# A change to a kernel

A Trainium2 kernel in Tile. Each change is traced through the code before it is run; then its result is given, and at the end why.

## The inputs

From the reference program:

~~~python
D_MODEL = 1024
BATCH = 1
SEQ = 512
DEPTH = 1
DEC_BATCH = 8
DEC_SEQ = 8
PAST_LEN = 2048
PAGE_SIZE = 128
D_CONV = D_MODEL
CONV_WIDTH = 3
HEAD_DIM = 64
N_HEADS = D_MODEL // HEAD_DIM
N_KV_HEADS = 4
GROUP = N_HEADS // N_KV_HEADS
WINDOW = 128
BLOCK = WINDOW
D_FF = 2816
Q_WIDTH = N_HEADS * HEAD_DIM
KV_WIDTH = N_KV_HEADS * HEAD_DIM
IN_WIDTH = 3 * D_CONV + Q_WIDTH + 2 * KV_WIDTH + 2 * D_MODEL
RMS_EPS = 1e-6
NEG_INF = -1e30
kernel_name = 'hybrid_conv_swa_sink_convffn_adaln_step'
_drawn_inputs = setup_inputs
def setup_inputs(seed: int = 0) -> dict:
    key = jax.random.key(seed)
    ks = jax.random.split(key, 24)
    f32 = jnp.float32
    def nrm(k, shape, scale=1.0):
        return jax.random.normal(k, shape, f32) * scale
    buf_len = min(WINDOW, PAST_LEN)
    return {
        'x_prompt': nrm(ks[0], (BATCH, SEQ, D_MODEL)),
        'x_sample': nrm(ks[1], (DEC_BATCH, DEC_SEQ, D_MODEL)),
        'c_prompt': nrm(ks[2], (BATCH, D_MODEL)),
        'c_sample': nrm(ks[3], (DEC_BATCH, D_MODEL)),
        'state_conv': nrm(ks[4], (DEPTH, DEC_BATCH, CONV_WIDTH - 1, D_CONV)),
        'cache_k_win': nrm(ks[5], (DEPTH, DEC_BATCH, buf_len, N_KV_HEADS, HEAD_DIM)),
        'cache_v_win': nrm(ks[6], (DEPTH, DEC_BATCH, buf_len, N_KV_HEADS, HEAD_DIM)),
        'state_ffn_conv': nrm(ks[7], (DEPTH, DEC_BATCH, CONV_WIDTH - 1, D_FF)),
        'norm1_g': 1.0 + nrm(ks[8], (DEPTH, D_MODEL), 0.01),
        'norm2_g': 1.0 + nrm(ks[9], (DEPTH, D_MODEL), 0.01),
        'w_ada': nrm(ks[10], (DEPTH, D_MODEL, 6 * D_MODEL), 0.3 * D_MODEL ** -0.5),
        'b_ada': nrm(ks[11], (DEPTH, 6 * D_MODEL), 0.01),
        'w_in': nrm(ks[12], (DEPTH, D_MODEL, IN_WIDTH), D_MODEL ** -0.5),
        'conv_w': nrm(ks[13], (DEPTH, CONV_WIDTH, D_CONV), CONV_WIDTH ** -0.5),
        'w_conv_out': nrm(ks[14], (DEPTH, D_CONV, D_MODEL), D_CONV ** -0.5),
        'attn_sinks': nrm(ks[15], (DEPTH, N_HEADS)),
        'w_attn_out': nrm(ks[16], (DEPTH, Q_WIDTH, D_MODEL), Q_WIDTH ** -0.5),
        'w_mix_out': nrm(ks[17], (DEPTH, D_MODEL, D_MODEL), D_MODEL ** -0.5),
        'w_up': nrm(ks[18], (DEPTH, D_MODEL, 2 * D_FF), D_MODEL ** -0.5),
        'ffn_conv_w': nrm(ks[19], (DEPTH, CONV_WIDTH, D_FF), CONV_WIDTH ** -0.5),
        'w_down': nrm(ks[20], (DEPTH, D_FF, D_MODEL), D_FF ** -0.5),
        'final_g': 1.0 + nrm(ks[21], (D_MODEL,), 0.01),
    }
def setup_inputs(seed=0):
    import zlib
    import numpy as np
    out = dict(_drawn_inputs(seed))
    spreads = {}
    factors = {'norm1_g': 11.233,
     'norm2_g': 180.612,
     'b_ada': 2.934,
     'attn_sinks': 200.0,
     'final_g': 160.653,
     'state_conv': 8.0,
     'state_ffn_conv': 5.763,
     'w_attn_out': 6.271}
    for name, (base, spread) in spreads.items():
        noise = np.random.default_rng([zlib.crc32(name.encode()), seed]).standard_normal(out[name].shape)
        drawn = base * np.exp(spread * noise) if base else spread * noise
        out[name] = __import__('jax').numpy.asarray(drawn.astype(out[name].dtype))
    for name, factor in factors.items():
        out[name] = (out[name] * factor).astype(out[name].dtype)
    return out
~~~

## The kernel

This version passes the check below. Parts that the changes do not touch are left out, as marked.

~~~python
from contextlib import ExitStack
import numpy as np
import concourse.bass as bass
import concourse.tile as tile
from concourse import mybir
from concourse._compat import with_exitstack
from concourse.masks import make_identity
F32 = mybir.dt.float32
F32R = mybir.dt.float32r
AF = mybir.ActivationFunctionType
ALU = mybir.AluOpType
AX = mybir.AxisListType
P = 128
D = 1024
NK = D // P
# ... lines 16 to 18 left out
GRP = [(0, 256), (256, 576)]
NKV = 4
HD = 64
# ... lines 22 to 25 left out
LATE = 2
# ... lines 27 to 51 left out
        at = CNS + q * 2 * P
# ... lines 53 to 61 left out
def step_kernel(ctx: ExitStack, tc: tile.TileContext, ins: dict, outs: list):
# ... lines 63 to 72 left out
    pa = ctx.enter_context(tc.tile_pool(name="pa", bufs=4, space=PSUM))
# ... lines 74 to 76 left out
    def slot(s, dt=F32, shape=None):
        return ap_.tile(shape or [P, NT], dt, tag="a", name=nm(s))
    def mmps():
        return pm.tile([P, 1024], F32, tag="mm", name=nm("mm"))
    def aux():
        return pa.tile([P, 512], F32, tag="aux", name=nm("aux"))
    pinned = []
# ... lines 84 to 121 left out
    def split_w_slots(raw):
        nk = raw.shape[1]
        parts = []
# ... lines 125 to 134 left out
        act.activation(lo, hi.bitcast(F32), AF.Copy, scale=-1.0)
# ... lines 136 to 155 left out
    def kstep(dst, w, xs, k, groups=(0, 1)):
        hi, lo = w
        xh, xl = xs[k]
        first, last = k == 0, k == len(xs) - 1
# ... lines 160 to 165 left out
        ps = mmps()
# ... lines 167 to 170 left out
    def product_g(w, xs, g, bank=None, between=None):
        a = aux() if bank is None else bank
        dst = a[:, : GRP[g][1] - GRP[g][0]]
        for k in range(len(xs)):
            kstep({g: dst}, w, xs, k, (g,))
            if between is not None and k == between[0]:
                between[1]()
        return dst
# ... lines 179 to 250 left out
    class RawOperands:
# ... lines 252 to 258 left out
        def sums(self):
# ... lines 260 to 263 left out
            dve.tensor_tensor(out=t[:, b], in0=r1[:, b], in1=t[:, a], op=ALU.add)
        def first(self):
            a, b = slice(0, HT), slice(HT, NT)
            self.x0 = slot("xh", F32R), slot("xl", F32R)
            act.activation(self.x0[0], self.r0, AF.Copy)
            self.put("x00", self.x0, a)
            self.put("n3", self.x0, b)
        def first_low(self):
            a, b = slice(0, HT), slice(HT, NT)
            self.low(self.x0, self.r0)
            dve.tensor_tensor(out=self.r0[:, a], in0=self.r1[:, a], in1=self.t[:, b], op=ALU.subtract)
        def second(self):
            a, b = slice(0, HT), slice(HT, NT)
            self.tt = slot("th", F32R), slot("tl", F32R)
            act.activation(self.tt[0], self.t, AF.Copy)
            self.put("n1", self.tt, a)
            self.put("t2", self.tt, b)
        def second_low(self):
            self.low(self.tt, self.t)
        def third(self):
            a, b, made = slice(0, HT), slice(HT, NT), self.made
            self.x1 = slot("xh", F32R), slot("xl", F32R)
            act.activation(self.x1[0], self.r1, AF.Copy)
# ... lines 287 to 293 left out
            act.activation(self.n4[0], self.r0[:, a], AF.Copy)
# ... lines 295 to 298 left out
    def pair_weights(ra, rb, moved=""):
        c0, c1 = slice(0, 4), slice(4, 8)
        w = {}
        def add(out, x, y):
            dve.tensor_tensor(out=out, in0=x, in1=y, op=ALU.add)
        def tiles():
            return [wp.tile([P, NK, P], F32R, tag=t, name=nm(t), bufs=S_BUFS) for t in ("whi", "wlo")]
        def high(name, src, get):
            w[name] = hi, lo = get()
            act.activation(hi, src, AF.Copy)
        def low(name, src):
            hi, lo = w[name]
            if name in moved:
                act.activation(lo, hi.bitcast(F32), AF.Copy, scale=-1.0)
                pool.dma_start(lo.bitcast(F32), src, accum_op=ALU.add)
# ... lines 314 to 317 left out
        def sums1():
            w["raw"] = slot("s3", shape=[P, 4, P])
            add(w["raw"], ra[:, c0], rb[:, c0])
            add(rb[:, c0], rb[:, c0], rb[:, c1])
        def sums2():
            add(ra[:, c0], ra[:, c0], rb[:, c0])
            add(ra[:, c1], ra[:, c1], ra[:, c0])
# ... lines 325 to 339 left out
    def pair_product(w, x, steps, out_a0, out_a1, out_b0, out_b1):
        X, Z = (aux()[:, :HT] for _ in range(2))
        Y = halves(mmps())[1][:, :HT]
        p5 = slot("p5")[:, :HT]
        def part(bank, wn, xn_, more=True):
            (hi, lo), xs = w[wn], x[xn_]
            for k in range(4):
                xh, xl = xs[k]
                passes = (hi(k), xh), (hi(k), xl), (lo(k), xh)
                for n, (wt, xx) in enumerate(passes):
                    matmul(
                        bank, wt, xx, start=not more and k + n == 0, stop=k + n == 5,
                        skip_group_check=more,
                    )
                tick(0.5)
        def minus(out, src):
            act.activation(out, src, AF.Copy, scale=-1.0)
        parts = [
# ... lines 358 to 362 left out
            (Z, "s4", "x11", lambda: out_a1(Z, p5, ALU.add)),
# ... lines 364 to 367 left out
        for at, (bank, wn, xn_, after) in enumerate(parts):
# ... lines 369 to 375 left out
    def load(dst, src):
        return tc.keep_in_program_order(nc.sync.dma_start(dst, src))
# ... lines 378 to 388 left out
    def x_load(i):
        hv = []
        for hh in range(2):
            t = slot("x", shape=[P, 512])
            cs = slice(hh * 512, hh * 512 + 512)
# ... lines 394 to 397 left out
            hv.append(t)
        xs_tok.append(hv)
# ... lines 400 to 403 left out
    def ada1_load(j):
        w = [[], []]
        for y in range(4):
            for x in range(2):
# ... lines 408 to 411 left out
                w[x].append(t)
        aw.append(w)
# ... lines 414 to 427 left out
    early.append(wide_load(K0, 1))
# ... lines 429 to 441 left out
    xTt = [wp.tile([P, 4, NT], F32, tag="oh", name=nm("xT"), bufs=2) for _ in range(2)]
    xT = [xTt[k // 4][:, k % 4, :] for k in range(NK)]
    def rows_rsqrt(out, src, n=P):
        dve.tensor_scalar(
            out=out, in0=src, scalar1=1.0 / D, scalar2=EPS, op0=ALU.mult, op1=ALU.add
# ... lines 447 to 455 left out
    def turn_in(i, hh):
        n = P if i < 4 else 64
        a = aux()
# ... lines 459 to 468 left out
    def turn_c():
        a = aux()
# ... lines 471 to 473 left out
        a = aux()
        transpose(a[:, :88], par, ident[:88, :88])
        dve.tensor_copy(out=parT, in_=a[:, :88])
    def factors(i0, i1):
        r = rs[:, i0:i1]
        dve.tensor_tensor(out=r, in0=part[:, 0, i0:i1], in1=part[:, 1, i0:i1], op=ALU.add)
        rows_rsqrt(r, r)
    def spread(dst, r, rows):
        matmul(
            dst, r.to_broadcast([P, P]), ident[:, rows[0] : rows[1]], start=True, stop=True
        )
    def spread_group(r, g, rows=(64, P)):
        a = aux()
# ... lines 487 to 493 left out
    def affine(out, sc_blk, g_col, n):
        dve.scalar_tensor_tensor(
# ... lines 496 to 499 left out
            op0=ALU.add,
            op1=ALU.mult,
# ... lines 502 to 504 left out
    def ada1_step(j):
        if j not in ada1_ps:
            ada1_ps[j] = aux()
# ... lines 508 to 517 left out
    def ada1_turn(j, row):
        a = aux()
        for e in range(2):
            transpose(a[:, e * P : e * P + P], row[:, e * P : e * P + P], ident)
        src = a[:, :256].rearrange("p (e y x r) -> p y x e r", e=2, y=2, x=2)[:, :, :, :, 0:9]
        k = slice(2 * j, 2 * j + 2)
        out = modT[:, 0:16, :].rearrange("p (x k) r -> p x k r", x=2)[:, :, k, :]
        bias = parT[:, 0:16].rearrange("p (x k) -> p x k", x=2)[:, :, k]
        dve.tensor_tensor(
            out=out, in0=src[:, 0], in1=bias.unsqueeze(3).to_broadcast([P, 2, 2, 9]), op=ALU.add
        )
        dve.tensor_tensor(out=out, in0=out, in1=src[:, 1], op=ALU.add)
        affine(A1[:, k, :], 8 + 2 * j, 48 + 2 * j, 2)
    def normed(k):
        xn.append(slot("xn"))
        dve.tensor_tensor(out=xn[k], in0=xT[k], in1=R, op=ALU.mult)
    def h_parts(k):
# ... lines 535 to 537 left out
        pool.tensor_tensor(out=d, in0=d, in1=bc(A[:, 1:9]), op=ALU.mult)
        pool.tensor_tensor(out=d, in0=d, in1=bc(B[:, 1:9]), op=ALU.add)
        act.activation(pv(hi), pv(t), AF.Identity, scale=A[:, 0:1], bias=B[:, 0:1])
        done = act.activation(sv(hi), sv(t), AF.Copy).ins
        dve.tensor_scalar(
            out=pv(t), in0=pv(t), scalar1=A[:, 0:1], scalar2=B[:, 0:1], op0=ALU.mult, op1=ALU.add
        )
        h.append((hi, lo))
# ... lines 546 to 550 left out
    def first_step(js, k):
        xh, xl = h[k]
        parts = [(j, wk[j][n](k), xh) for j in js for n in (0, 1)]
        parts += [(j, wk[j][0](k), xl) for j in js]
        for n, (j, wt, x) in enumerate(parts):
            for g, (c0, c1) in enumerate(GRP):
# ... lines 557 to 560 left out
    wk_parts = [
        [wp.tile([P, NK, P], F32R, tag=tag, name=nm(tag), bufs=S_BUFS) for tag in ("whi", "wlo")]
        for _ in range(3)
    ]
    wk = [((lambda k, x=x: x[0][:, k, :]), (lambda k, x=x: x[1][:, k, :])) for x in wk_parts]
    def early_high(w, x, k0=0, k1=4):
        c, m = slice(4 * x + k0, 4 * x + k1), slice(w * P, w * P + P)
        src = early_q[:, c, :] if w == 2 else early[x][:, k0:k1, m]
        hi, lo = wk_parts[w]
        hi, lo = hi[:, c, :], lo[:, c, :]
        act.activation(hi, src, AF.Copy)
# ... lines 572 to 574 left out
    def keep_warm(bank, n):
        for _ in range(n):
# ... lines 577 to 591 left out
    warm = aux()
# ... lines 593 to 605 left out
    kps = [halves(mmps()) for _ in range(2)]
# ... lines 607 to 612 left out
    kps.append([aux()[:, :256], aux()[:, :320]])
# ... lines 614 to 635 left out
    pinned.clear()
    xT_dram = dp.tile([2, P, 4, NT], F32, name="xT_dram")
    for x in range(2):
        for y in range(2):
            c = slice(2 * y, 2 * y + 2)
            tc.keep_in_program_order(nc.gpsimd.dma_start(xT_dram[x, :, c], xTt[x][:, c]))
    kT = []
    for j in (2, 0, 1):
        t = slot("kT")
        for x, (c0, c1) in zip(kps[j], GRP):
            nc.scalar.activation(t[:, c0:c1], x, AF.Copy, scale=HD**-0.5 if j == 2 else 1.0)
        kT.append(t)
# ... lines 648 to 656 left out
    with tc.issue_after(last_load.ins):
        raws = []
        for kk in range(2):
            raws.append(wide_load(4352, kk))
    for raw in raws:
# ... lines 662 to 665 left out
        wv.append((hi, lo))
    st_conv = state_load(ins["state_conv"], NK)
    V = [slot("V", shape=[P, 2, 256]) for _ in range(3)]
    def vt(i):
        return V[i // 2][:, i % 2, :]
    def tok_cols(t, i):
        at = i * P if i < 4 else NT - P
        return t[:, at : at + P]
    for i in range(5):
        ps = aux()
# ... lines 676 to 681 left out
        nc.scalar.copy(vt(i), ps[:, :256])
    nvs = nv_s[0].rearrange("b w h d -> b w (h d)")
    nks = nk_s[0].rearrange("b w h d -> b w (h d)")
    nc.gpsimd.dma_start(nv_p[0, 0].rearrange("w h d -> w (h d)"), vt(3))
    nc.gpsimd.dma_start(nvs[:, 120:128, :], vt(4)[64:128, :])
    for i in (3, 4):
        a = aux()
# ... lines 689 to 696 left out
    HALF = (slice(0, 64), slice(64, 128))
    KS, QS, ready = {}, {}, {}
    qS = slot("qS", shape=[P, 2, 2, 4, 2, 2, 8])
    qX = slot("qX", shape=[P, 2, 2, 4, 2, 8])
    def key_parts(hd):
        mine, other = HALF[hd % 2], HALF[1 - hd % 2]
        kh, kl = slot("kh", F32R, [P, 512]), slot("kl", F32R, [P, 512])
        split(kh[mine], kl[mine], pv(kT[hd // 2])[mine])
        for x in (kh, kl):
            nc.gpsimd.dma_start(x[other].bitcast(F32), x[mine].bitcast(F32))
        KS[hd] = kh, kl
    def queries(t, ps=None):
        scale = HD**-0.5 if ps is None else 1.0
        if ps is None:
            ps = product(weights(kpm(w_in, Q0 + t * P), NK), h)
        low = slot("low", F32R, [P, 512])
        hd, g2 = t // 2, t % 2
        qq = [slot("q", F32R, [P, 512]) for _ in range(2)]
        for par in range(2):
            nc.scalar.activation(qq[par][HALF[par]], pv(ps)[HALF[par]], AF.Copy, scale=scale)
        for par in range(2):
            q, mine, other = qq[par], HALF[par], HALF[1 - par]
            nc.vector.scalar_tensor_tensor(
                out=low[mine], in0=pv(ps)[mine], scalar=scale, in1=q[mine].bitcast(F32),
                op0=ALU.mult, op1=ALU.subtract,
            )
            nc.gpsimd.dma_start(q[other].bitcast(F32), low[mine].bitcast(F32))
            QS[4 * hd + 2 * g2 + par] = q
            ready[hd] = ticks[0] + Q_TICKS
            dst = qS[:, hd // 2, :, :, par, g2, :] if par == hd % 2 else qX[:, hd // 2, :, :, g2, :]
            nc.vector.tensor_scalar(
                out=dst[mine], in0=sv(ps)[mine].rearrange("p (q b t) -> p q b t", q=2, b=4),
                scalar1=scale, scalar2=None, op0=ALU.mult,
            )
        if g2 == 1:
            par = 1 - hd % 2
            for q in range(2):
                nc.gpsimd.dma_start(
                    qS[HALF[1 - par], hd // 2, q, :, par, :, :].rearrange("p b g t -> p b (g t)"),
                    qX[HALF[par], hd // 2, q].rearrange("p b g t -> p b (g t)"),
# ... lines 737 to 746 left out
    nd = con[:, 0:256]
# ... lines 748 to 753 left out
    nc.vector.tensor_scalar(out=nsnk, in0=snk, scalar1=-1.0, scalar2=None, op0=ALU.mult)
    snks = cp.tile([P, 4], F32, tag="snks", name="snks")
    sel = cp.tile([P, 4, 4], F32, tag="sel", name="sel")
    nc.vector.tensor_tensor(
# ... lines 758 to 760 left out
        op=ALU.mult,
# ... lines 762 to 764 left out
    nc.vector.tensor_scalar(out=nsnks, in0=snks, scalar1=-1.0, scalar2=None, op0=ALU.mult)
    par2 = cp.tile([74, P], F32, tag="par2", name="par2")
    for dst, src in (
        (par2[:66], ins["ffn_conv_w"].rearrange("o a (r c) -> (o a r) c", c=P)),
        (par2[66:], ins["final_g"].rearrange("(r c) -> r c", c=P)),
    ):
        with tc.issue_after(h_ready[0]):
            tc.keep_in_program_order(nc.gpsimd.dma_start(dst, src))
    par2T = cp.tile([P, 74], F32, tag="par2T", name="par2T")
    def state_in(rows, nm_, n):
        t = cp.tile([P, 16 * n], F32, tag=nm_, name=nm_)
        ps = aux()
# ... lines 777 to 781 left out
    pinned.append(pe)
    ot = [wp.tile([P, 4, NT], F32, tag="oh", name=nm("o"), bufs=2) for _ in range(2)]
    def softmax(s, n, sinks, nsinks, w):
# ... lines 785 to 797 left out
        nc.vector.tensor_tensor(out=es, in0=sinks, in1=nmx, op=ALU.add)
        nc.scalar.activation(es, es, AF.Exp)
        nc.vector.tensor_tensor(out=den, in0=den, in1=es, op=ALU.add)
        nc.vector.reciprocal(out=den, in_=den)
        for x in range(n):
            nc.vector.tensor_scalar(
                out=s[x // 2][:, x % 2, :w], in0=s[x // 2][:, x % 2, :w],
                scalar1=den[:, x : x + 1], scalar2=None, op0=ALU.mult,
            )
    caches = {}
    def cache_load(q):
        caches[q] = []
        for x in (2 * q, 2 * q + 1):
            for src in ("cache_k_win", "cache_v_win"):
# ... lines 812 to 815 left out
                caches[q].append(t)
    def decode_scores(q, s, cV):
        kTc = []
        for raw, v in (caches[q][:2], caches[q][2:]):
            cV.append(v)
            a = aux()
# ... lines 822 to 827 left out
            kTc.append(t)
            yield False
        s += [slot("s", shape=[P, 2, 256]) for _ in range(2)]
        S = [aux() for _ in range(2)]
        for j in range(2):
            at = j * 256
            lhs = qS[:, j, q].rearrange("p b x g t -> p (b x g t)")
            for b in range(4):
                for hf in range(2):
                    matmul(
                        S[hf][32 * b : 32 * b + 32, at : at + P],
                        lhs[HALF[hf], 32 * b : 32 * b + 32],
                        kTc[b // 2][HALF[hf], b % 2, j, :],
                        start=True, stop=True,
                    )
            for hf in range(2):
                matmul(
                    S[hf][:, at + P : at + 2 * P], lhs[HALF[hf]], tok_cols(kT[j][HALF[hf]], 4),
                    start=True, stop=True,
                )
            for hf in range(2):
                hd = 2 * j + hf
                nc.vector.scalar_tensor_tensor(
                    out=s[j][:, hf, :], in0=nds[:, q, :], scalar=slo[:, hd : hd + 1],
                    in1=S[hf][:, at : at + 256], op0=ALU.mult, op1=ALU.add,
                )
            yield False
        softmax(s, 4, snks, nsnks, 256)
        yield False
    def decode_values(q, s, cV):
        pt = []
        for kt in range(2):
            a = aux()
            for hd in range(4):
                transpose(
                    a[:, hd * P : hd * P + P], s[hd // 2][:, hd % 2, kt * P : kt * P + P], ident
                )
            t = slot("pt", shape=[P, 512])
            nc.scalar.copy(t, a)
            pt.append(t)
            yield False
        yield False
# ... lines 870 to 887 stand in the diff
                )
                nc.scalar.copy(
                    oX[HALF[hf]].rearrange("p g (b t) -> p g b t", b=4), src[:, 1 - hf]
                )
                nc.sync.dma_start(dst[HALF[1 - hf]], oX[HALF[hf]])
            yield False
    def prompt_scores(hd, i):
        w = 256 if i else P
# ... lines 896 to 914 stand in the diff
        pts = []
        for kt in range(2 if i else 1):
            a = aux()
            for par in range(2):
                for x in range(2):
                    at = (2 * par + x) * P
                    transpose(
                        a[:, at : at + P], ss[x][:, par, kt * P : kt * P + P], ident
                    )
            t = slot("pt", shape=[P, 512])
            nc.scalar.copy(t, a)
            pts.append(t)
        return pts
    def prompt_values(hd, i, pts):
        nkt = len(pts)
        O = aux()
        for n in range(2 * nkt):
            kt, par = n // 2, n % 2
            done = nc.tensor.matmul(
                O[HALF[par], :256],
                vt(i - nkt + 1 + kt)[:, hd * 64 : hd * 64 + 64],
# ... lines 936 to 940 left out
        nc.scalar.copy(
            ot[hd // 2][:, 2 * (hd % 2) : 2 * (hd % 2) + 2, i * P : i * P + P],
            O[:, :256].rearrange("p (g c) -> p g c", g=2),
        )
    def attention():
        units = [(hd, i) for hd in range(4) for i in range(4)]
        s, pts = {}, {}
        for n in range(len(units) + 3):
            if n in CACHE_AT:
                cache_load(CACHE_AT.index(n))
            if n < len(units):
                hd, i = units[n]
                while 4 * hd + 3 not in QS or ticks[0] < ready[hd]:
                    yield False
                s[n] = prompt_scores(hd, i)
# ... lines 956 to 962 left out
        before = None
        for n in range(3):
# ... lines 965 to 967 left out
            if before is not None:
# ... lines 969 to 977 left out
    def conv(u, w0, w1, w2, st):
        nc.gpsimd.tensor_copy(out=b10(u)[:, :, 0:2], in_=st)
        y = slot("y", shape=[P, 594])
        act.activation(y[:, :592], u[:, 0:592], AF.Copy, scale=w0)
        conv_taps(y, u, w1, w2)
        return y
    def conv_taps(y, u, w1, w2):
        for at, w in ((1, w1), (2, w2)):
            dve.scalar_tensor_tensor(
                out=y[:, :592], in0=u[:, at : at + 592], scalar=w, in1=y[:, :592],
                op0=ALU.mult, op1=ALU.add,
            )
    def conv_times(ps, y):
        t = slot("cy")
        dve.tensor_tensor(out=pv(t), in0=pv(ps), in1=pv(y), op=ALU.mult)
        dve.tensor_tensor(out=b8(sv(t)), in0=b8(sv(ps)), in1=b10(y)[:, :, 0:8], op=ALU.mult)
# ... lines 994 to 1000 left out
    def state_out(n, dst_p, dst_s):
        a = aux()
        t = slot("so", shape=[P, 512])
        parts = [(0, 2 * n, dst_p, 0)]
        parts += [(2 * n + r0, min(P, 16 * n - r0), dst_s, r0) for r0 in range(0, 16 * n, P)]
        for x, (c0, c, dst, r0) in enumerate(parts):
            transpose(a[:c, x * P : x * P + P], sto[:, c0 : c0 + c], ident)
        for x, (c0, c, dst, r0) in enumerate(parts):
            nc.scalar.copy(t[:c, x * P : x * P + P], a[:c, x * P : x * P + P])
            rows = dst.rearrange("o b r (m c) -> (o b r m) c", c=P)
            nc.gpsimd.dma_start(rows[r0 : r0 + c], t[:c, x * P : x * P + P])
    def side_by_side(ps, ks, cols):
        order = [(k, j) for k in reversed(ks) for j in (3, 0, 1, 2)]
        for n, (k, j) in enumerate(order):
# ... lines 1015 to 1020 left out
    def modulation(c0):
        ps = aux()
        cols = [[None] * 4 for _ in range(NK)]
# ... lines 1024 to 1036 left out
        t = aux()
# ... lines 1038 to 1041 left out
        nc.vector.tensor_tensor(
# ... lines 1043 to 1048 left out
            op=ALU.add,
# ... lines 1050 to 1063 left out
    class Job:
# ... lines 1065 to 1069 left out
        def prepare(self, moved="", late=False):
            self.w, t = pair_weights(*self.raws, moved=moved)
            order = {0: "sums1 ah al", 1: "bh bl", 3: "dh dl sums2", 4: "ch", 5: "cl"}
            if late:
                order = {0: "sums1", 1: "ah al", 2: "bh bl", 3: "dh dl sums2", 4: "ch", 5: "cl"}
            return {at: [t[n] for n in names.split()] for at, names in order.items()}
    def joined(*parts):
        out = {}
        for part in parts:
            for at, fs in part.items():
                out.setdefault(at, []).extend(fs)
        return {at: (lambda fs=fs: [f() for f in fs]) for at, fs in out.items()}
    def branch_outs(m):
        ts, ys = [slot("g") for _ in range(2)], ycv[m : m + 2]
        def first_half(e, ps):
            dve.tensor_tensor(out=ts[e][:, :HT], in0=ps, in1=ys[e][:, :HT], op=ALU.mult)
        def second_half(e, x, y, op):
            t, v = ts[e], ys[e]
            dve.tensor_tensor(out=t[:, HT:], in0=x, in1=y, op=op)
            dve.tensor_tensor(out=t[:, HT:512], in0=t[:, HT:512], in1=v[:, HT:512], op=ALU.mult)
            nc.gpsimd.tensor_tensor(out=b8(sv(t)), in0=b8(sv(t)), in1=b10(v)[:, :, 0:8], op=ALU.mult)
        gcv.extend(ts)
# ... lines 1092 to 1095 left out
    def gate_outs(x, m):
        ta, tb = (slot("sg") for _ in range(2))
# ... lines 1098 to 1104 left out
        def b0(ps):
            sigmoid(tb[:, :HT], ps)
            sigmoid(ta[:, HT:], ta[:, HT:])
            for e, t in enumerate((ta, tb)):
# ... lines 1109 to 1121 left out
    ya, w_next, raw_ao, o, late = [], {}, {}, [], []
    def conv_outs(m):
        gs = [gate(0, m + e) for e in range(2)]
        ts = [slot("ya") for _ in range(2)]
        ya.extend(ts)
        late.extend(
            lambda t=t, g=g: dve.tensor_tensor(out=t, in0=t, in1=g, op=ALU.mult) for t, g in zip(ts, gs)
# ... lines 1129 to 1141 left out
    for m in range(NK):
        if m in (5, 6):
            src, dst = ((ins["cache_k_win"], nks), (ins["cache_v_win"], nvs))[m - 5]
            tc.keep_in_program_order(
                nc.gpsimd.dma_start(
                    dst[:, 0:120, :].rearrange("b (x w) c -> b x (w c)", x=2),
# ... lines 1148 to 1159 left out
        ps = product(w, h)
        if m == 0:
            stT = state_in(st_conv, "stT", NK)
        if m == 1:
            a = aux()
# ... lines 1165 to 1171 left out
        if m == NK - 1:
            jobs[0].load()
            pinned += [pe, act, dve]
# ... lines 1175 to 1178 left out
        ps = product(w, h)
        u = padded()
        dve.tensor_tensor(out=u[:, 2:514], in0=pv(ps), in1=pv(c_sb), op=ALU.mult)
        dve.tensor_tensor(
            out=b10(u)[:, :, 2:10], in0=b8(sv(ps)), in1=b8(sv(c_sb)), op=ALU.mult
        )
        keep_state(u, m, NK)
        def taps(u=u, m=m):
            ycv.append(
# ... lines 1188 to 1192 left out
    def g_at(kp, name):
        def f():
            while len(gp) <= kp:
                gp.append(RawOperands(gcv[len(gp)], gcv[len(gp) + 4], made_g))
# ... lines 1197 to 1212 left out
    for n, at in plan.items():
        jobs[n].after = {p: g_list(names) for p, names in at.items()}
    n_conv = len(jobs) - 4
    for n in range(4):
        if n:
            jobs[n_conv + n].before = {
                1: [lambda n=n: late[2 * n - 2]()], 2: [lambda n=n: late[2 * n - 1]()],
# ... lines 1220 to 1225 left out
    def part_o(n):
        for k in range(len(o), n):
            o.append(split_slot(ot[k // 4][:, k % 4, :], "o"))
    for n, job in enumerate(jobs):
# ... lines 1230 to 1243 left out
    turn = [0, 4, 1, 5, 2, 6, 3, 7]
    gb = {m: gate(1, m) for m in turn[:2]}
    mix_jobs = [Job(wmx, m * P, made_m, lambda m=m: mix_outs(m)) for m in (1, 3)]
    for n, m in enumerate(turn):
        if n + 2 < NK:
            w_next[n + 2] = split_w(raw_ao.pop(n + 2))
        if n + 3 < NK:
            raw_ao[n + 3] = load_w(kpm(wao, turn[n + 3] * P), NK)
        if n == NK - 2:
            w_mix0 = weights(kpm(wmx, 0), NK)
        ps = product(w_next.pop(n), o)
        if n == 0:
            for f in late[-2:]:
                f()
        if n == 3:
            pinned.clear()
# ... lines 1260 to 1264 left out
        if n + 2 < NK:
            gb[turn[n + 2]] = gate(1, turn[n + 2])
        dve.tensor_tensor(out=t, in0=ps, in1=t, op=ALU.mult)
        dve.tensor_tensor(out=t, in0=t, in1=ya[m], op=ALU.add)
# ... lines 1269 to 1283 left out
    def residual(ps, xt, blk, c0=0, c1=NT):
        p1 = min(c1, 512)
        dve.scalar_tensor_tensor(
            out=xt[:, c0:p1], in0=ps[:, : p1 - c0], scalar=modT[:, blk, 0:1], in1=xt[:, c0:p1],
            op0=ALU.mult, op1=ALU.add,
        )
        if c1 > 512:
            t = sp.tile([P, 64], F32, tag="rt", name=nm("rt"))
            dve.tensor_tensor(
                out=b8(t), in0=b8(ps[:, p1 - c0 :]), in1=bc(modT[:, blk, 1:9]), op=ALU.mult
            )
            dve.tensor_tensor(out=sv(xt), in0=sv(xt), in1=t, op=ALU.add)
    acc = slot("acc")
    def squares(xt, m, c0=0, c1=NT):
        if m == 0:
            return act.activation(acc[:, c0:c1], xt[:, c0:c1], AF.Square)
        sq = slot("sq")
        done = act.activation(sq[:, c0:c1], xt[:, c0:c1], AF.Square)
        dve.tensor_tensor(
            out=acc[:, c0:c1], in0=acc[:, c0:c1], in1=sq[:, c0:c1], op=ALU.add
# ... lines 1304 to 1307 left out
    x1t = [wp.tile([P, 4, NT], F32, tag="oh", name=nm("x1"), bufs=2) for _ in range(2)]
# ... lines 1309 to 1325 left out
    late = []
    def mix_late_weights(m):
        late.append(split_w_slots(load_w(kpm(wmx, m * P), NK)))
    w_up, w_dn = ins["w_up"][0], ins["w_down"][0]
    ws = []
    def up_weights(c):
        ws.append(split_w_moved(load_w(kpm(w_up, c * P), NK)))
    pinned += [pe, act, dve]
# ... lines 1334 to 1344 left out
    pinned.clear()
    def mix_late(m, g, between=None):
        ps = product_g(late[m - NK + 3], mixed, g, between=between)
# ... lines 1348 to 1350 left out
    def norm2_rows(g):
        a = aux()
# ... lines 1353 to 1355 left out
        src = a[:, 2 * i0 : 2 * i1].rearrange("p (i e) -> p i e", e=2)[:, :, 0]
        rows_rsqrt(r2[:, i0:i1], src)
    h2 = [(slot("2h", F32R), slot("2l", F32R)) for _ in range(NK)]
    h2_raw = {}
    def norm2_scale(g, k):
# ... lines 1361 to 1365 left out
        dve.scalar_tensor_tensor(
            out=t[:, c0:p1], in0=x1[k][:, c0:p1], scalar=A2[:, k, 0:1], in1=R[g][:, : p1 - c0],
            op0=ALU.mult, op1=ALU.mult,
        )
        if c1 > 512:
            s = sv(t)
            nc.gpsimd.tensor_tensor(out=b8(s), in0=b8(sv(x1[k])), in1=bc(A2[:, k, 1:9]), op=ALU.mult)
            dve.tensor_tensor(out=s, in0=s, in1=R[g][:, p1 - c0 :], op=ALU.mult)
            nc.gpsimd.tensor_tensor(
                out=b8(s), in0=b8(s), in1=bc(modT[:, 24 + k, 1:9]), op=ALU.add
            )
        return t
    def norm2_parts(g, k, t):
# ... lines 1379 to 1383 left out
        dve.scalar_tensor_tensor(
            out=lo[:, c0:p1], in0=t[:, c0:p1], scalar=B, in1=hi[:, c0:p1].bitcast(F32),
            op0=ALU.add, op1=ALU.subtract,
# ... lines 1387 to 1395 left out
    pinned.append(pe)
# ... lines 1397 to 1399 left out
    def first_parts():
        R[0] = spread_group(r2, 0)
        ahead.extend([norm2_scale(0, 0), norm2_scale(0, 1)])
        for k in range(NORM2[2]):
            norm2_parts(0, k, ahead.pop(0))
            ahead.append(norm2_scale(0, k + 2))
    mix_late(NK - 2, 1, (NORM2[1], first_parts))
    mix_late(NK - 1, 1)
    def ffn_conv(ps, m):
        u = padded()
        if isinstance(ps, list):
            act.copy(u[:, 2:258], ps[0])
            act.copy(u[:, 258:514], ps[1][:, :256])
            last = ps[1][:, 256:320]
        else:
            act.copy(u[:, 2:514], pv(ps))
            last = sv(ps)
        act.copy(b10(u)[:, :, 2:10], b8(last))
        keep_state(u, m, NF)
        y = conv(u, par2T[:, m : m + 1], par2T[:, 22 + m : 23 + m], par2T[:, 44 + m : 45 + m], stF[:, :, :, m])
        act.activation(y[:, :592], y[:, :592], AF.Gelu)
        return y
    class TokenTile:
        def __init__(self, i):
            self.i = i
            self.rows = slice(0, P) if i < 4 else slice(64, P)
            self.ps = [aux() for _ in range(2)]
        def turn(self, ks):
            for k in ks:
                transpose(
                    self.ps[k // 4][:, (k % 4) * P : (k % 4) * P + P], tok_cols(x1[k], self.i), ident
                )
        def finish(self, queues):
            r, i = self.rows, self.i
            out = [slot("yo", shape=[P, 512]) for _ in range(2)]
            fr = r3[r, i : i + 1]
            act.activation(out[0][r], self.ps[0][r], AF.Copy, scale=fr)
            dve.tensor_scalar(
                out=out[1][r], in0=self.ps[1][r], scalar1=fr, scalar2=None, op0=ALU.mult
            )
            for hh, queue in enumerate(queues):
                cs = slice(hh * 512, hh * 512 + 512)
                dst = y_p[0, i * P : i * P + P, cs] if i < 4 else y_s.flatten_outer_dims()[:, cs]
                queue.dma_start(dst, out[hh][r])
    class FfnTile:
        def __init__(self, m):
            self.m = m
        def copies(self, ps):
            self.u = u = padded()
            if isinstance(ps, list):
                act.copy(u[:, 2:258], ps[0])
                act.copy(u[:, 258:514], ps[1][:, :256])
                last = ps[1][:, 256:320]
            else:
                act.copy(u[:, 2:514], pv(ps))
                last = sv(ps)
            act.copy(b10(u)[:, :, 2:10], b8(last))
            self.state()
        def state(self):
            nc.gpsimd.tensor_copy(
                out=b10(self.u)[:, :, 0:2], in_=stF[:, :, :, self.m]
            )
            keep_state(self.u, self.m, NF)
        def first_tap(self):
            self.y = slot("y", shape=[P, 594])
            act.activation(
                self.y[:, :592], self.u[:, 0:592], AF.Copy, scale=par2T[:, self.m : self.m + 1]
# ... lines 1467 to 1474 left out
        def high(self):
            if self.m >= FB:
                fc.append(self.t)
                return
            self.hi = slot("fh", F32R)
            act.activation(self.hi, self.t, AF.Copy)
        def low(self):
# ... lines 1482 to 1485 left out
            fa.append((self.hi, lo))
    class FfnPair(FfnTile):
# ... lines 1488 to 1510 left out
        def times(self):
            self.t = t = slot("cy")
            n = 512 - HT
            dve.tensor_tensor(out=t[:, :HT], in0=self.x0, in1=self.y[:, :HT], op=ALU.mult)
            dve.tensor_tensor(out=t[:, HT:512], in0=self.x1[:, :n], in1=self.y[:, HT:512], op=ALU.mult)
            nc.gpsimd.tensor_tensor(
                out=b8(sv(t)), in0=b8(self.x1[:, n:]), in1=b10(self.y)[:, :, 0:8], op=ALU.mult
            )
    def merged(*parts):
        out = {}
        for at in range(8):
            fs = [f for p in parts for f in p.get(at, [])]
# ... lines 1523 to 1541 left out
    acc2 = [mmps() for _ in range(2)]
    first = [halves(x) for x in acc2] + [None]
    pend = [(0, k) for k in range(NK)] + [(1, k) for k in (0, 4, 1, 5, 2, 6, 3, 7)]
    for at, (g, k) in enumerate(pend):
        if at >= NORM2[2]:
            norm2_parts(g, k, ahead.pop(0))
        if NORM2[2] <= at < len(pend) - 2:
            ahead.append(norm2_scale(*pend[at + 2]))
        if at > NORM2[2]:
            norm2_whole(*pend[at - 1 - NORM2[2]])
        if at == 0:
            first[2] = [aux()[:, :256], aux()[:, :320]]
        if at < len(pend) - 2:
            for dst, w in zip(first, ws):
                kstep(dst, w, h2, k, (g,))
        if at == NORM2[3]:
            norm2_rows(1)
        if at == NORM2[4]:
            R[1] = spread_group(r2, 1)
            pinned.extend([dve, act])
# ... lines 1562 to 1565 left out
    for dst, w in zip(first, ws):
        for g, k in pend[-2:]:
            kstep(dst, w, h2, k, (g,))
    made2, made3, fa, fc = {}, {}, [], []
    tiles = [FfnTile(m) for m in range(4)]
    ops = [PairOperands(h2, kp, made2, h2_raw) for kp in range(4)]
    def w_split(raw):
        hi, lo = (wp.tile([P, NK, P], F32R, tag=t, name=nm(t), bufs=S_BUFS) for t in ("whi", "wlo"))
        act.activation(hi, raw, AF.Copy)
# ... lines 1575 to 1641 left out
    for m0, m1 in FCH:
        if m0:
            fa = []
        before = None
        for m in range(max(m0, 4), m1):
# ... lines 1647 to 1653 left out
            if m + 1 < m1:
                if m + 2 < m1:
                    pairs[m + 2] = FfnPair(m + 2)
                beside.append(beside_pair(before, pairs[m + 1].prepare()))
            else:
                wd = {}
                raw = [down_load(j, m0, min(m1, FB)) for j in range(4 if m1 > FB else 2)]
                beside.append(beside_pair(before, None))
                beside.append({2: [lambda: wd.update({0: split_w(raw[0])})],
# ... lines 1663 to 1673 left out
        if m1 < NF:
            pairs = {m1: FfnPair(m1)}
            steps = None
            ps = [mmps() for _ in range(2)]
            n = m1 - m0
            for k0, k1 in ((0, n - 2), (n - 2, n)):
                for j in range(2):
                    for k in range(k0, k1):
                        kstep(halves(ps[j]), wd[j], fa, k)
# ... lines 1683 to 1685 left out
            for m in range(2, NK):
                if m + 1 < NK:
                    wd[m + 1] = split_w(down_load(m + 1, m0, m1))
                acc_m = product(wd[m], fa)
# ... lines 1690 to 1699 left out
    def summed(m, c0=0, c1=NT, last=False):
        sq = acc3 if m == 0 else slot("sq")
        act.activation(sq[:, c0:c1], x1[m][:, c0:c1], AF.Square)
        if m and not last:
            dve.tensor_tensor(
                out=acc3[:, c0:c1], in0=acc3[:, c0:c1], in1=sq[:, c0:c1], op=ALU.add
            )
        x = x1[m][:, c0:c1]
        act.activation(x, x, AF.Copy, scale=par2T[:, 66 + m : 67 + m])
        return sq
    def final_rows(g, sq=None):
        a = mmps()
        i0, i1, step = (0, 2, 512) if g == 0 else (2, 5, 2)
        parts = [acc3] if sq is None else [acc3, sq]
        for n, x in enumerate(parts):
            for i in range(i0, i1):
                dst = a[:, (i - i0) * step : (i - i0) * step + 2]
                matmul(dst, tok_cols(x, i), ones[:, 0:2], start=n == 0, stop=n == len(parts) - 1)
        src = a[:, : (i1 - i0) * step].rearrange("p (i e) -> p i e", e=step)[:, :, 0]
        rows_rsqrt(r3[:, i0:i1], src)
    late, wd_raw = [], {2: raw[2], 3: raw[3]}
    jobs = [Job(w_dn[FB * P :, :], m * P, made3, lambda m=m: mix_outs(m, 40)) for m in range(0, NK - LATE, 2)]
    fs, ops, first_steps = {}, {}, {}
    def down_high(k):
        fs[k] = slot("fh", F32R), slot("fl", F32R)
        act.activation(fs[k][0], fc[k], AF.Copy)
# ... lines 1726 to 1735 left out
    def finish():
        before.times()
        before.high()
    work = {
        "wd": next_down, "dl": next_raw, "gelu": before.gelu, "times": finish,
# ... lines 1741 to 1750 left out
    for at, n in ((0, 3), (1, 2), (3, 3), (4, 1), (5, 1)):
        for j in range(n):
            work[f"j{at}{j}"] = lambda at=at, j=j: first_steps[at][j]()
    turn = (
# ... lines 1755 to 1765 left out
    for m in range(NK):
        acc_m = product(wd[m], fa)
        for name in turn[m].split():
            work[name]()
        residual(acc_m, x1[m], 40 + m)
    after = {}
    for n, job in enumerate(jobs):
        nxt = {}
        if n + 1 < len(jobs):
            nxt = jobs[n + 1].prepare("BD", n == 0)
        if n + 2 < len(jobs):
            jobs[n + 2].load()
        elif n + 2 == len(jobs):
            raws = [down_load(m, FB, NF) for m in range(NK - LATE, NK)]
        else:
            nxt = {2 * x + 1: [lambda x=x: late.append(split_w_slots(raws[x]))] for x in range(LATE)}
        if n + 1 == len(jobs):
            nxt = {**nxt, 4: [lambda: state_out(NF, nff_p[:], nff_s[:])]}
        sums2 = {x: [lambda m=m: summed(m)] for x, m in after.items()}
        pair_product(job.w, made3["op"], joined(nxt, sums2), *job.outs())
        after = {4: 2 * n, 6: 2 * n + 1}
    pinned.clear()
    for m in after.values():
        summed(m)
    fa = [fs[k] for k in range(NK)]
    def down_late(m, g):
        ps = product_g(late[m - NK + LATE], fa, g, mmps())
        residual(ps, x1[m], 40 + m, *GRP[g])
        return summed(m, *GRP[g], last=(m, g) == (NK - 1, 0))
    for m in range(NK - LATE, NK):
# ... lines 1796 to 1814 stand in the diff
    "x_prompt", "x_sample", "c_prompt", "c_sample", "state_conv", "cache_k_win", "cache_v_win",
    "state_ffn_conv", "norm1_g", "norm2_g", "w_ada", "b_ada", "w_in", "conv_w", "w_conv_out",
    "attn_sinks", "w_attn_out", "w_mix_out", "w_up", "ffn_conv_w", "w_down", "final_g",
]
_OUTS = [
    (1, 512, 1024), (8, 8, 1024), (1, 1, 2, 1024), (1, 1, 128, 4, 64), (1, 1, 128, 4, 64),
    (1, 1, 2, 2816), (1, 8, 2, 1024), (1, 8, 128, 4, 64), (1, 8, 128, 4, 64), (1, 8, 2, 2816),
]
def kernel(**inputs):
    import concourse.bacc as _bacc
    import concourse.tile as _tile
    from concourse.bass_utils import run_bass_kernel_spmd as _run
    nc = _bacc.Bacc("TRN2", target_bir_lowering=False, num_devices=1, dynamic_dma_scratch_size=4096)
    arrays, args = {}, {}
    for name in _INS:
        arrays[f"in_{name}"] = np.ascontiguousarray(inputs[name])
    arrays["in_consts"] = shape_constants()
    for name, a in arrays.items():
        args[name[3:]] = nc.dram_tensor(name, a.shape, mybir.dt.from_np(a.dtype), kind="ExternalInput").ap()
    outs = [
        nc.dram_tensor(f"out_{i}", shape, F32, kind="ExternalOutput").ap()
        for i, shape in enumerate(_OUTS)
# ... lines 1837 to 1841 left out
~~~

## The check

Each version is built for the chip and then run in the instruction-level simulator with its race detector on. The run must end, and the outputs must be finite and agree with the reference within bounds. A version can fail by a data race, a semaphore race, a deadlock, NaN or inf, wrong values, a read of memory that it has not written, or a refusal by the build. The simulator fills memory that was never written with NaN and refuses most reads of bytes that still belong to an earlier tile. Tile gives a tile its slot at its first write; tiles of one tag take their slots in the order in which the code first writes them, while other ready work may be reordered; a deadlock over slots is found when the kernel is built.

## Change 1, to the kernel above

~~~diff
--- before.py
+++ after.py
@@ -870,18 +870,19 @@
         c = slice(512 + 32 * q, 512 + 32 * q + 32)
         for j in range(2):
             O = aux()
-            matmul(O, vt(4)[:, j * P : j * P + P], pt[1], start=True, stop=False)
-            p4 = pt[0].rearrange("p (h b r) -> p h b r", h=4, b=4)
-            o4 = O.rearrange("p (h b r) -> p h b r", h=4, b=4)
+            parts = [(vt(4)[:, j * P : j * P + P], pt[1], slice(0, P))]
             for b in range(4):
-                matmul(
-                    o4[:, :, b, :], cV[b // 2][:, b % 2, j * P : j * P + P], p4[:, :, b, :],
-                    start=False, stop=(b == 3),
-                )
+                parts.append((cV[b // 2][:, b % 2, j * P : j * P + P], pt[0], slice(32 * b, 32 * b + 32)))
+            for n, (v, x, r) in enumerate(parts):
+                for hf in range(2):
+                    at = (2 * j + hf) * P
+                    matmul(
+                        O[HALF[hf], r], v[:, HALF[hf]], x[:, at + r.start : at + r.stop],
+                        start=n == 0, stop=n == 4,
+                    )
             oX = slot("oX", shape=[P, 2, 32])
             for hf in range(2):
-                src = O[HALF[hf]].rearrange("p (h b x g t) -> p h x g b t", h=4, b=4, x=2, g=2)
-                src = src[:, 2 * j + hf]
+                src = O[HALF[hf], :P].rearrange("p (b x g t) -> p x g b t", b=4, x=2, g=2)
                 dst = ot[j][:, 2 * hf : 2 * hf + 2, c]
                 nc.scalar.copy(
                     dst[HALF[hf]].rearrange("p g (b t) -> p g b t", b=4), src[:, hf]
@@ -896,19 +897,20 @@
         k0 = (i - 1) * P if i else 0
         ss = [slot("s", shape=[P, 2, 256]) for _ in range(2)]
         kh, kl = (x[:, k0 : k0 + 256] for x in KS[hd])
-        for x in range(2):
-            S = aux()
-            for e in range(2):
-                q = QS[4 * hd + 2 * x + e][:, i * P : i * P + P]
-                dst = S[:, e * 256 : e * 256 + 256]
-                matmul(dst, q, kh, start=True, stop=False)
-                matmul(dst, q, kl, start=False, stop=True)
-            for e in range(2):
-                nc.vector.scalar_tensor_tensor(
-                    out=ss[x][:, e, :w], in0=nd[:, 256 - w : 256],
-                    scalar=2.0 ** (-8.0 * (4 * hd + 2 * x + e + 1) / 16),
-                    in1=S[:, e * 256 : e * 256 + w], op0=ALU.mult, op1=ALU.add,
-                )
+        q = [QS[4 * hd + n][:, i * P : i * P + P] for n in range(4)]
+        S = [aux() for _ in range(2)]
+        dst = [S[n % 2][:, n // 2 * 256 : n // 2 * 256 + 256] for n in range(4)]
+        for n in range(4):
+            matmul(dst[n], q[n], kh, start=n < 2, stop=False, skip_group_check=True)
+        for n in range(4):
+            mine = HALF[n % 2]
+            matmul(dst[n], q[n][mine], kl[mine], start=False, stop=True, skip_group_check=True)
+        for n in range(4):
+            nc.vector.scalar_tensor_tensor(
+                out=ss[n // 2][:, n % 2, :w], in0=nd[:, 256 - w : 256],
+                scalar=2.0 ** (-8.0 * (4 * hd + n + 1) / 16),
+                in1=dst[n][:, :w], op0=ALU.mult, op1=ALU.add,
+            )
         softmax(ss, 4, snk[:, 4 * hd : 4 * hd + 4], nsnk[:, 4 * hd : 4 * hd + 4], w)
         return ss
     def prompt_turn(i, ss):
@@ -1796,19 +1798,24 @@
         down_late(m, 1)
     down_late(NK - LATE, 0)
     final_rows(1)
-    for i in (2, 3, 4):
+    for i in (2, 3):
         tt = TokenTile(i)
         tt.turn(range(NK))
         tt.finish((nc.sync, nc.sync))
+    tts = [TokenTile(i) for i in range(2)]
     for m in range(NK - LATE + 1, NK - 1):
         down_late(m, 0)
-    tts = [TokenTile(i) for i in range(2)]
     for tt in tts:
         tt.turn(range(NK - 1))
+    pinned.extend([pe, act, dve])
     sq = down_late(NK - 1, 0)
     final_rows(0, sq)
+    tt = TokenTile(4)
+    tt.turn(range(NK))
+    for t in tts:
+        t.turn((NK - 1,))
+    tt.finish((nc.sync, nc.sync))
     for tt, last in zip(tts, (nc.sync, nc.scalar)):
-        tt.turn((NK - 1,))
         tt.finish((last, nc.sync))
 _TC = {"schedule_with_timeline_sim": True}
 _INS = [
~~~

### Trace

1. The diff, hunk by hunk.
 - `decode_values`: five matmuls over one whole `O` (tag "aux") become ten, each on one partition half of `O` and on columns `r`; the copy-out view shrinks to `O[HALF[hf], :P]`.
 - `prompt_scores`: two "aux" banks `S[0]`, `S[1]` are taken together; the hi product comes first for n = 0..3, then a half-contraction `kl` product; `start=n < 2`; DVE reads `dst[n]`.
 - Tail: token tile 4 moves from the `(2, 3, 4)` loop to after `final_rows(0, sq)`; `tts` is created earlier; `pinned.extend([pe, act, dve])` is added; `t.turn((NK - 1,))` for both `tts` comes after tile 4's transposes, and their `finish` calls come after tile 4's.

2. `decode_values`, indices. `pt[kt]` holds head hd at columns `hd * P`, and rows of `s` are ordered (b x g t) by the `lhs` rearrange, 4·2·2·8 = 128. For j=0, hf=0: at=0; n=0 multiplies `vt(4)[:, 0:64]` by `pt[1][:, 0:128]` into O[0:64, 0:128]. For b=2: `cV[1][:, 0, 0:64]` by `pt[0][:, 64:96]` into O[0:64, 64:96]. Last trip, j=1, hf=1, b=3: at=384, `pt[0][:, 480:512]`, V columns 192:256, O[64:128, 96:128]. The head is 2j+hf in scores, in `pt` and in V alike. The copy-out view has t=8 and the x axis is chosen by `src[:, hf]`, as before once the h axis was removed. The indices agree.

3. `decode_values`, accumulation. Can the n=0 start of hf=1 clear the bits of hf=0's open group? The PSUM page of the Trainium skill gives the zero region of a first matmul as the bank times only the 32-partition quadrants written. hf=0 writes quadrants 0 and 1, and hf=1 writes 2 and 3. n=0 covers all 128 columns, so n=1..4 add to set bits. Both contract over 128 partitions and differ only in column tile, which may share a bank. No fault is found here.

4. `prompt_scores`, operands. `queries` writes `q[HALF[par]]` as the high part and DMAs the low part into the other half; par is n % 2. `key_parts` copies both `kh` and `kl` into both halves. So `q[n]·kh` over 128 partitions gives qh·kh + ql·kh, and `q[n][mine]·kl[mine]` with `mine = HALF[n % 2]` gives qh·kl. Only ql·kl is dropped, a product of two residuals. The result stays finite and close.

5. `prompt_scores`, banks and bits. The map is n=0 → S[0] columns 0:256, n=1 → S[1] 0:256, n=2 → S[0] 256:512, n=3 → S[1] 256:512. n=0 and n=1 carry `start`, clearing their banks' bits; n=2 and n=3 then overwrite clear bits. Do different row tiles hit one bank? n=0 and 2 use rows 0..63 with S[0]; n=1 and 3 use rows 64..127 with S[1], so each row tile has its own bank. If n=2 ran before n=0, would its bits be lost? The data would survive, but the later `start` would clear the bits and make n=2's `kl` product overwrite. `pinned.append(pe)` stands before attention; its mechanism is in left-out lines. Reads use `dst[n][:, :w]` with `ss[n // 2][:, n % 2]`, the same heads as before.

6. `prompt_scores`, slots. Two aux tiles are live at once, with no yield inside. Beside `X` and `Z` of a pair product that makes four, equal to `bufs=4` of pool `pa`. Older aux tiles are read earlier in program order, so no cycle follows.

7. Tail, first trips. `aux()` is `[P, 512]` F32, 2 KiB, one bank, and the tag has four slots. Tiles 2 and 3 take two slots each and give them back through their `finish` reads. `TokenTile(0)` and `TokenTile(1)` then name four aux tiles. `range(NK - LATE + 1, NK - 1)` is range(7, 7), empty. `tt.turn(range(NK - 1))` writes k=0..3 into `ps[0]` and k=4..6 into `ps[1]` of both: all four tiles are first written, so all four slots are held.

8. Who releases those four? Their only readers are in `finish`: `act.activation(out[0][r], self.ps[0][r], ...)` and `dve.tensor_scalar(out=out[1][r], in0=self.ps[1][r], ...)`. `down_late` takes its bank from `mmps()` and `final_rows` from `mmps()`, so neither touches aux.

9. Next, `tt = TokenTile(4)` and `tt.turn(range(NK))` first-write a fifth and sixth aux tile. Each needs a slot from step 7. Could the scheduler simply run the `tts` finishes first? Their inputs `r3` are ready after `final_rows(0, sq)`, and `ps[0]` already holds all its blocks.

10. The added `pinned.extend([pe, act, dve])` stands before all of this. The code that reads `pinned` is left out; the printed `tc.keep_in_program_order`, the engine handles put in the list and the `pinned.clear()` calls show it as holding those engines to program order. Under that, ACT's program order has `tt.finish` of tile 4 first, reading tile 4's `ps[0]`, and only then the `tts` reads of `ps[0]`. DVE has the same order for `ps[1]`. PE has tile 4's eight transposes before `t.turn((NK - 1,))`.

11. The cycle: tile 4's first transpose waits for an aux slot; a slot is freed by a `tts` finish read on ACT or DVE; those reads stand behind tile 4's finish reads on the same engines; those wait for tile 4's transposes. Pinning of ACT and DVE closes it even if transposes were free to move. In the version before, tile 4 finished ahead of the first writes of `tts`, so the six tiles were never live together.

12. Other tail effects. Tile 4's data needs `r3` column 4 from `final_rows(1)`, and `x1` columns 448:576 of all eight blocks, whose group-0 part of block 7 is not involved (columns start at 256). Values would be right if it ran.

13. Weighing: hunks 1 and 2 trace as correct. The tail asks for six live aux tiles in program order out of four slots, on every schedule that honours the pinning. The build's slot allocation is expected to find the cycle and report a deadlock; the remaining doubt is the unprinted meaning of `pinned`.

Verdict before the run: it deadlocks (chance of passing: 8 in 100).

### Result

The version deadlocked.

~~~text
DeadlockException: Deadlock detected!
Tile aux1756_11748 (needed by I-11750, InstMatmult from kernel.py::89) is waiting for a slot of tag 'aux' of pool 'pa' (bufs=4); all of that tag's slots are held by aux1749_11694, aux1750_11695, aux1751_11696, aux1752_11697.
If the tiles on a line above must be live at the same time, raise bufs= for their tag or give some of them another tag.
  line 1845, in kernel: with _tile.TileContext(nc, **_TC) as tc:
~~~

## Trying a fix

Steps 7 to 11 found this. The message's holders aux1749 to aux1752 are the four banks of `tts`; the waiting aux1756 is the first bank of `TokenTile(4)`, blocked at its first transpose. Tile 4 needs banks outside tag "aux"; one `mmps()` tile has room for both.

~~~diff
--- before.py
+++ after.py
@@ -1426,5 +1426,6 @@
             self.i = i
             self.rows = slice(0, P) if i < 4 else slice(64, P)
-            self.ps = [aux() for _ in range(2)]
+            wide = mmps() if i == 4 else None
+            self.ps = [aux() for _ in range(2)] if i < 4 else [wide[:, :512], wide[:, 512:]]
         def turn(self, ks):
             for k in ks:
~~~

Only the four `tts` banks then claim "aux" slots. Tile 4 takes one `mmps()` tile of 1024 F32 columns, two banks. The earlier "mm" tiles of `down_late` and `final_rows` have their readers ahead in program order, so their slots come free without tile 4. The order of the tail is kept. The risk left is a fault in the attention hunks or the pinned tail that the deadlock hid; both traced as sound. Chance of passing: 86 in 100.

The patched version passed the check.

The run confirms that the fault is cured and all hunks pass together; none was tested alone, and the patched version was not run on a chip. Nothing of the change is given up. "Needs banks outside tag "aux"" is too strong: tile 4 could follow the `tts` finishes. "Only the four `tts` banks" overlooks tiles 2 and 3, which take aux slots and release them. The "mm" slot count is in left-out lines.

## Why change 1 failed

The rule that decides the case: a tile takes its slot at its first write, as the check's description of Tile says, the tag has `bufs=4`, and the slot comes free only after the tile's reads. Six tiles of one tag cannot be live over four slots. Before change 1, the loop `for i in (2, 3, 4)` finished tile 4 before `tts` were first written.

On a chip. The build stops while the instructions are being ordered, so no program exists and nothing reaches a chip.

The trace in hindsight. Steps 7 to 11 decided it, and the run of the patched version agrees: with tile 4's banks out of the tag and the order of the tail kept, the deadlock is gone.

Step 10 inferred the effect of `pinned` from printed lines, since the code that reads it is left out. The message names slots and holders but not the pinning, so whether the cycle closes without it was not tried. The failing build stopped before the first two hunks could run. They ran in the patched version and passed with the rest, which supports steps 2 to 6 but tests neither hunk alone.

To carry over. When a change moves a tile's work between the first writes and the releasing reads of other tiles of its tag, count the tiles live at that point against `bufs`. Then check whether anything, such as an engine held to program order or a data dependence, puts the releasing uses behind the new request.
